# A change to a kernel

A Trainium2 kernel in raw Bass. Each change is traced through the code before it is run; then its result is given, and at the end why.

## The inputs

From the reference program:

~~~python
D_MODEL = 1024
BATCH = 1
SEQ = 256
DEPTH = 2
DEC_BATCH = 8
DEC_SEQ = 1
PAST_LEN = 1024
PAGE_SIZE = 128
CONV_W = D_MODEL // 4
CONV_K = 31
POOL_W = D_MODEL // 4
POOL_WINDOWS = (2, 4, 8, 16)
POOL_GROUPS = len(POOL_WINDOWS)
POOL_GW = POOL_W // POOL_GROUPS
POOL_BUF = max(POOL_WINDOWS) - 1
HEAD_DIM = 64
ATTN_W = D_MODEL - CONV_W - POOL_W
N_HEADS = ATTN_W // HEAD_DIM
N_KV_HEADS = 2
IDX_HEADS = 4
IDX_DIM = 64
INDEX_TOPK = 256
ROPE_THETA = 500000.0
ROPE_FRAC = 4
Q_BLOCK = 128
D_FF = 2816
D_MIX = CONV_W + POOL_W + ATTN_W
NORM_EPS = 1e-6
IN_SPLITS = (2 * CONV_W, POOL_W, ATTN_W, N_KV_HEADS * HEAD_DIM, N_KV_HEADS * HEAD_DIM,
             IDX_HEADS * IDX_DIM, IDX_DIM, IDX_HEADS)
D_IN = sum(IN_SPLITS)
kernel_name = 'hymba_conv_pool_dsa_decoder_step'
~~~

The reference program's inputs, by name, type and shape:

~~~text
x_prompt: float32 [1, 256, 1024]
x_sample: float32 [8, 1, 1024]
cache_k: float32 [2, 80, 128, 2, 64]
cache_v: float32 [2, 80, 128, 2, 64]
cache_kidx: float32 [2, 80, 128, 64]
state_conv: float32 [2, 8, 30, 256]
state_pool: float32 [2, 8, 15, 256]
page_table: int32 [8, 8]
ffn1_norm_pre: float32 [2, 1024]
ffn1_w_gate: float32 [2, 1024, 2816]
ffn1_w_up: float32 [2, 1024, 2816]
ffn1_w_down: float32 [2, 2816, 1024]
ffn1_norm_post: float32 [2, 1024]
mix_norm_pre: float32 [2, 1024]
w_in: float32 [2, 1024, 1860]
conv_dw: float32 [2, 31, 256]
conv_dw_bias: float32 [2, 256]
conv_ln_gain: float32 [2, 256]
conv_ln_bias: float32 [2, 256]
conv_pw: float32 [2, 256, 256]
pool_w: float32 [2, 4, 64, 64]
pool_scale: float32 [2, 256]
w_out: float32 [2, 1024, 1024]
mix_norm_post: float32 [2, 1024]
ffn2_norm_pre: float32 [2, 1024]
ffn2_w_gate: float32 [2, 1024, 2816]
ffn2_w_up: float32 [2, 1024, 2816]
ffn2_w_down: float32 [2, 2816, 1024]
ffn2_norm_post: float32 [2, 1024]
~~~

## The kernel

This version passes the check below. Parts that the changes do not touch are left out, as marked.

~~~python
from contextlib import ExitStack
import numpy as np
import concourse.bass as bass
from concourse import mybir
F32, F32R, I32 = mybir.dt.float32, mybir.dt.float32r, mybir.dt.int32
AL = mybir.AluOpType
ACT = mybir.ActivationFunctionType
AX = mybir.AxisListType
D, DFF, DEPTH = 1024, 2816, 2
NP, NB = 256, 8
NT = NP + NB
KD, KF = D // 128, DFF // 128
HD, NH, IH = 64, 8, 4
PAGE, NPG = 128, 8
PAST = PAGE * NPG
TOPK_P, TOPK_S = 64, 256
CK, PB = 31, 15
EPS = 1e-6
SCALE = HD ** -0.5
U_FFN = 3 * KF
N_IN, N_OUT = 16, 8
U_MIX = U_FFN
U_FFN2 = U_MIX + N_IN + N_OUT
UNITS = U_FFN2 + U_FFN
RAW, SPLIT, KV = 6, 3, 4
TAIL = 3
DIRECT = range(U_MIX + 9, U_MIX + 15)
SPARE = 3
assert (U_MIX + 15) % RAW == SPARE and UNITS % RAW == 0
PRE1, POST1, PREM, POSTM, PRE2, POST2, PRE1N = (8 * i for i in range(7))
DW = 56
DWB, LNG, LNB, PSC = DW + 2 * CK, DW + 2 * CK + 2, DW + 2 * CK + 4, DW + 2 * CK + 6
NPAR = PSC + 2
C_ID, C_PERM, C_DUP, C_DUPP, C_SWAP, C_ONE = (128 * i for i in range(6))
C_COS = 768
C_SIN = C_COS + NT
C_CNT = C_SIN + NT
C_CA0 = C_CNT + 2 * NT
C_CA1 = C_CA0 + 128
C_WIM = C_CA1 + 256
C_WXM = C_WIM + 32
C_OWN = C_WXM + 128
NCONST = C_OWN + 128
SHIFTS = (27, 23, 19, 15, 11, 7, 3, 0)
NS = PAST + 1
ORDER = (0, 1, 7, 2, 3, 4, 5, 6)
WARM = 9
BIG = 1e30
TAKEN = -2e38
SIGNALS = dict(
    w_hi=UNITS, w_lo=UNITS, unit_done=UNITS,
    gs=2 * KF, silu=2 * KF, us=2 * KF, mid=2 * KF, h_hi=2 * KF, h_lo=2 * KF,
    y_done=14, y_out=3, sq_post=24, y_sum=12, mm_post=3, rms_post=3, y_new=24, h_new=24,
    x_all=8, x_hi=24, x_lo=24, sq_pre=24, mm_pre=24, rms_pre=3, rstd=3,
# ... lines 55 to 65 left out
FIRST = dict(y_new=8, w_hi=3, w_lo=3, x_hi=8, x_lo=8, sq_pre=8, mm_pre=8, rms_pre=1, rstd=1,
             unit_done=1, gs=1, us=1, mid=1, h_lo=1)
def build(nc, xT, wts, par, cst, ptab, digits, kT, vC, kxT, scT, spT,
          yT, okT, ovT, okiT, ocP, ocS, opP, opS):
    ctx = ExitStack()
    with ctx:
        at = [nc.sbuf_base + 64 - nc.sbuf_base % 64]
        def place(name, shape, dt, where=at):
            n = 4 * int(np.prod(shape[1:]))
            t = nc.alloc_sbuf_tensor_at(name, shape, dt, offset=where[0])
            where[0] += -(-n // 32) * 32
            assert where[0] <= nc.sbuf_usable_end, (name, where[0])
            return t
# ... lines 79 to 88 left out
        s1 = [at[0] + 4 * KD * NT]
        h_hi = place("h_hi", [128, KF, NT], F32R)
        s1_end = at[0]
        s_whole = [at[0]]
        s2 = [at[0] + 4 * KD * NT]
        h_lo = place("h_lo", [128, KF, NT], F32R)
        s2_end = at[0]
        s_sq = [at[0]]
# ... lines 97 to 116 left out
        LA = place("LA", [128, 2 * 136], F32)
        LQ = place("LQ", [128, 4, 32], F32)
# ... lines 119 to 129 left out
        X = place("X", [128, NS], F32, s1)
# ... lines 131 to 142 left out
        Z = place("Z", [128, NS], F32)
# ... lines 144 to 179 left out
        PS = ctx.enter_context(nc.psum_tensor("PS", [128, 8, 512], F32))
        sem = {n: ctx.enter_context(nc.semaphore(n)) for n in SIGNALS}
        raw_full = [ctx.enter_context(nc.semaphore(f"raw_full{i}")) for i in range(RAW)]
        kv_full = [ctx.enter_context(nc.semaphore(f"kv_full{i}")) for i in range(KV)]
        result = ctx.enter_context(nc.semaphore("result"))
        vx_full = ctx.enter_context(nc.semaphore("vx_full"))
        vr_full = ctx.enter_context(nc.semaphore("vr_full"))
        vx_late = ctx.enter_context(nc.semaphore("vx_late"))
        layout = ctx.enter_context(nc.semaphore("layout"))
        setup, inputs, tables, pars_full, kx_full, state_full, stored = (
            ctx.enter_context(nc.semaphore(n))
# ... lines 191 to 196 left out
        CONV_BANKS = (3, 4, 5, 7)
        def at_layer(L, name, k):
            return L * SIGNALS[name] + (k + FIRST.get(name, 0))
        ffn_loop = (KF - 1) // 3
        @block.sync
        def _(sp):
            def unit(n, i=0):
                if n % UNITS - RAW in DIRECT:
                    sp.wait_ge(sem["unit_done"], FIRST["unit_done"] + n - RAW + 1)
                elif not isinstance(i, int) or n >= RAW:
                    sp.wait_ge(sem["w_hi"], i * RAW + (n - RAW + 1))
                    sp.wait_ge(sem["w_lo"], i * RAW + (n - RAW + 1))
                src = wts[n] if isinstance(i, int) else \
                    wts[bass.ds(i * RAW + n, 1)].rearrange("a p n -> p (a n)")
                sp.dma_start(raw[:, n % RAW, :], src).then_inc(raw_full[n % RAW], 16)
            def page(n):
                return sp.value_load(tab[0:1, n:n + 1] if isinstance(n, int) else tab[0:1, bass.ds(n, 1)], min_val=0, max_val=kT.shape[1] - 1)
            def cache(src, L, q, g, at):
                sp.dma_start(kv[:, q, bass.ds(g * PAGE, PAGE)] if not isinstance(g, int) else
                             kv[:, q, g * PAGE:g * PAGE + PAGE],
                             src[L, bass.ds(at, 1)].rearrange("b p n -> (b p) n")) \
                    .then_inc(kv_full[q], 16)
            def batch(src, L, q, places, name, k):
                sp.wait_ge(sem[name], at_layer(L, name, k))
                for g in range(NPG):
                    cache(src, L, q, g, places[g])
            def first_values(L, q, places):
                for g in range(NPG):
                    sp.dma_start(vx[:, q, g * PAGE:g * PAGE + PAGE],
                                 vC[L, bass.ds(places[2 * q][g], 1)].rearrange("b p n -> (b p) n")).then_inc(vx_full, 16)
            def spare_values(L, q, places):
                for g in range(NPG):
                    sp.dma_start(raw[:, SPARE + q, g * PAGE:g * PAGE + PAGE],
                                 vC[L, bass.ds(places[2 * q + 1][g], 1)].rearrange("b p n -> (b p) n")).then_inc(vr_full, 16)
# ... lines 231 to 240 left out
            sp.wait_ge(tables, 48)
            for L in range(DEPTH):
                n = L * UNITS + RAW
                places = {}
                def read(*sequences):
                    for b in sequences:
                        places[b] = [page(g + b * NPG) for g in range(NPG)]
                with sp.Fori(0, NPG) as g:
                    for j in range(RAW):
                        unit(n + j, g)
# ... lines 251 to 255 left out
                n += NPG * RAW
                with sp.Fori(0, NPG // 2) as i:
                    for j in range(RAW):
                        unit(n + j, i)
# ... lines 260 to 281 left out
                n = L * UNITS + U_FFN2
                last = (L + 1) * UNITS + (RAW if L + 1 < DEPTH else TAIL)
                with sp.Fori(0, (last - n) // RAW) as i:
                    for j in range(RAW):
                        unit(n + j, i)
                for n in range(last - (last - n) % RAW, last):
                    unit(n)
            for i, d in enumerate(ORDER):
                sp.wait_ge(sem["h_new"], at_layer(DEPTH - 1, "h_new", SIGNALS["h_new"] - KD + i + 1))
                sp.dma_start(yT[:, d, :], h[:, d, :]).then_inc(result, 16)
            sp.wait_ge(result, KD * 16)
        def raw_ready(e, L, u, i=0):
            e.wait_ge(raw_full[u % RAW], L * (16 * UNITS // RAW) + i * 16 + 16 * (u // RAW + 1))
        def split_free(e, L, u, i=0):
            back = SPLIT + (len(DIRECT) if u in range(DIRECT.stop, DIRECT.stop + SPLIT) else 0)
            e.wait_ge(sem["unit_done"], at_layer(L, "unit_done", i * RAW + (u - back + 1)))
        @block.scalar
        def _(act):
            def split(L, u, i=0):
                raw_ready(act, L, u, i)
                split_free(act, L, u, i)
                act.activation(w_hi[:, u % SPLIT, :], raw[:, u % RAW, :], ACT.Copy) \
                    .then_inc(sem["w_hi"], 1 + (len(DIRECT) if u == DIRECT.stop else 0))
            def warm(i, func):
                act.activation(junk[:, i:i + 1], epsb[:, 0:1], func)
            def pre(L, k0, gain, u):
                for i, d in enumerate(ORDER):
                    act.wait_ge(sem["h_new"], at_layer(L, "h_new", k0 + i + 1))
                    act.activation(x_hi[:, d, :], h[:, d, :], ACT.Copy,
                                   scale=pars[:, gain + d:gain + d + 1]).then_inc(sem["x_hi"], 1)
                    act.activation(sq[:, d, :], h[:, d, :], ACT.Square).then_inc(sem["sq_pre"], 1)
                split(L, u)
                act.wait_ge(sem["mm_pre"], at_layer(L, "mm_pre", k0 + KD))
                act.activation(rstd[:, :], PS[:, 7, 0:NT], ACT.Sqrt,
                               scale=1.0 / D, bias=epsb[:, 0:1]).then_inc(sem["rms_pre"], 1)
            def post(L, n, nxt):
                for d in range(KD):
                    if n == 1:
                        act.wait_ge(sem["unit_done"], at_layer(L, "unit_done", U_MIX + N_IN + d + 1))
                    elif d < KD - 1:
                        act.wait_ge(sem["y_done"], at_layer(L, "y_done", 7 * (n // 2) + d + 1))
                    else:
                        act.wait_ge(sem["unit_done"], at_layer(L, "unit_done", U_FFN if n == 0 else UNITS))
                    if d == 0:
                        act.activation(y[:, 0, :], PS[:, 0, 0:NT], ACT.Copy).then_inc(sem["y_out"], 1)
                    act.activation(sq[:, d, :], PS[:, d, 0:NT], ACT.Square).then_inc(sem["sq_post"], 1)
                split(L, (U_FFN, U_FFN2, UNITS)[n] + 1)
                act.wait_ge(sem["mm_post"], at_layer(L, "mm_post", n + 1))
                four, at = (1, 0) if n == 1 else (4, 1)
                act.activation(rstd_post[:, :], PS[:, 0, 0:NT], ACT.Sqrt,
                               scale=four / D, bias=epsb[:, at:at + 1]).then_inc(sem["rms_post"], 1)
                pre(L, 8 * n, nxt, (U_FFN, U_FFN2, UNITS)[n] + 2)
                warm(1 + n, ACT.Tanh if n == 0 else ACT.Silu)
            def ffn(L, u0, f0):
                def silu(f, i=0):
                    act.wait_ge(sem["gs"], at_layer(L, "gs", i * 3 + (f0 + f + 1)))
                    act.activation(gs[:, f % 3, :], gs[:, f % 3, :], ACT.Silu).then_inc(sem["silu"], 1)
                def hi(f, k, i=0):
                    act.wait_ge(sem["mid"], at_layer(L, "mid", i * 3 + (f0 + f + 1)))
                    out = h_hi[:, k, :] if isinstance(k, int) else h_hi[:, bass.ds(k, 1), :]
                    act.activation(out, us[:, f % 3, :], ACT.Copy).then_inc(sem["h_hi"], 1)
                silu(0)
                split(L, u0 + 3)
                with act.Fori(0, ffn_loop) as i:
                    for f in range(1, 4):
                        split(L, u0 + 2 * f + 2, i)
                        silu(f, i)
                        split(L, u0 + 2 * f + 3, i)
                        hi(f - 1, i * 3 + (f - 1), i)
                split(L, u0 + 46)
                hi(KF - 1, KF - 1)
                split(L, u0 + 47)
                with act.Fori(0, 3) as i:
                    for k in range(48, 54):
                        split(L, u0 + k, i)
                warm(4 + f0 // KF, ACT.Sqrt)
                split(L, u0 + 66)
            def mixer(L):
                u0 = U_MIX
                def tanh(c):
                    act.wait_ge(sem["chunk"], at_layer(L, "chunk", 5 + 2 * c))
                    act.activation(cg[:, c, :], cg[:, c, :], ACT.Tanh, scale=0.5).then_inc(sem["tanh"], 1)
                for m in range(3, 7):
                    split(L, u0 + m)
                tanh(0)
                split(L, u0 + 7)
                for n, (bank, out) in enumerate(((4, relu[:, 0:2, :]), (5, relu[:, 2:4, :]),
                                                 (6, relu0[:, 0:2, :]), (7, relu0[:, 2:4, :]))):
                    act.wait_ge(sem["idx_p"], at_layer(L, "idx_p", n + 1))
                    act.activation(
                        out, PS[:, bank, 0:out.shape[1] * out.shape[2]].rearrange("p (a b) -> p a b", a=2),
                        ACT.Relu, scale=SCALE).then_inc(sem["idx_relu"], 1)
                split(L, u0 + 8)
                tanh(1)
                act.wait_ge(sem["idx_d"], at_layer(L, "idx_d", 1))
                act.activation(rd[:, 0:PAST], PS[:, 4:6, :].rearrange("p a b -> p (a b)"), ACT.Relu, scale=SCALE)
                act.activation(rd[:, PAST:], PS[:, 6, 0:1], ACT.Relu, scale=SCALE).then_inc(sem["idx_dr"], 1)
                act.wait_ge(sem["idx_s"], at_layer(L, "idx_s", 1))
                act.activation(X[:, 0:PAST], PS[:, 4:6, :].rearrange("p a b -> p (a b)"), ACT.Copy)
                act.activation(X[:, PAST:], PS[:, 6, 0:1], ACT.Copy).then_inc(sem["idx_x"], 1)
                act.wait_ge(sem["v_t"], at_layer(L, "v_t", 1))
                act.activation(vn[:, :, :], PS[:, 6, 128:384].rearrange(
# ... lines 384 to 399 left out
                def exps(j):
                    act.wait_ge(sem["s_masked"], at_layer(L, "s_masked", j + 1))
                    for a in range(2):
                        for b, (lo, hi) in enumerate(((0, 256), (256, 384))):
                            t = sp_[:, j % 2, a, lo:hi]
                            ins = act.activation(t, t, ACT.Exp, scale=SCALE,
                                                 bias=spm[:, j % 2, 2 * a + b:2 * a + b + 1],
                                                 accum_out=sps[:, j % 2, 2 * a + b:2 * a + b + 1])
                    ins.then_inc(sem["p_exp"], 1)
# ... lines 409 to 431 left out
                for c in range(2):
                    ins = act.activation(cacc[:, c, :], cacc[:, c, :], ACT.Silu,
                                         scale=pars[:, LNG + c:LNG + c + 1], bias=pars[:, LNB + c:LNB + c + 1])
                ins.then_inc(sem["c_silu"], 1)
                act.wait_ge(sem["c_silu"], at_layer(L, "c_silu", 1))
                act.activation(cp_hi[:, :, :], cacc[:, :, :], ACT.Copy).then_inc(sem["c_hi"], 1)
                act.wait_ge(sem["p_st"], at_layer(L, "p_st", 1))
                act.activation(pTs[:, :, :].rearrange("p c (q r) -> p c q r", q=4),
                               PS[:, 6:8, :].rearrange("p a b -> p (a b)").rearrange(
                                   "p (c q x) -> p c q x", c=NPG, q=4)[:, :, :, 0:16], ACT.Copy).then_inc(sem["p_stc"], 1)
                act.wait_ge(sem["pool_y"], at_layer(L, "pool_y", 1))
                act.activation(pl_hi[:, :, :], pw[:, :, :], ACT.Copy).then_inc(sem["pl_hi"], 1)
                act.wait_ge(sem["c_out"], at_layer(L, "c_out", 1))
                act.activation(h_hi[:, 0:2, :], PS[:, 4:6, 0:NT], ACT.Copy).then_inc(sem["c_ohi"], 1)
                act.wait_ge(sem["unit_done"], at_layer(L, "unit_done", u0 + N_IN))
                for c in range(2):
                    ins = act.activation(h_hi[:, 2 + c, :], PS[:, 6 + c, 0:NT], ACT.Copy,
                                         scale=pars[:, PSC + c:PSC + c + 1])
                ins.then_inc(sem["pl_ohi"], 1)
                act.wait_ge(sem["v_used"], at_layer(L, "v_used", 2))
                for q in range(4):
                    ins = act.activation(osb[32 * q:32 * q + 8, :, :], PS[32 * q:32 * q + 8, 2:4, 0:128], ACT.Copy)
                ins.then_inc(sem["o_sc"], 1)
                split(L, u0 + 18)
                act.wait_ge(sem["o_ms"], at_layer(L, "o_ms", 1))
                act.activation(h_hi[:, 4:8, NP:], ms[:, :, :], ACT.Copy).then_inc(sem["o_shi"], 1)
                warm(0, ACT.Sqrt)
                for m in range(19, 25):
                    split(L, u0 + m)
            act.wait_ge(inputs, 48)
            act.wait_ge(setup, 1)
            for u in range(TAIL):
                act.wait_ge(raw_full[u], 16)
                act.activation(w_hi[:, u, :], raw[:, u, :], ACT.Copy).then_inc(sem["w_hi"], 1)
            for d in ORDER:
                act.activation(x_hi[:, d, :], h[:, d, :], ACT.Copy,
                               scale=pars[:, PRE1 + d:PRE1 + d + 1]).then_inc(sem["x_hi"], 1)
                act.activation(sq[:, d, :], h[:, d, :], ACT.Square).then_inc(sem["sq_pre"], 1)
            act.wait_ge(sem["mm_pre"], KD)
            act.activation(rstd[:, :], PS[:, 7, 0:NT], ACT.Sqrt, scale=1.0 / D,
                           bias=epsb[:, 0:1]).then_inc(sem["rms_pre"], 1)
            with act.Fori(0, DEPTH) as L:
                ffn(L, 0, 0)
                post(L, 0, PREM)
                mixer(L)
                post(L, 1, PRE2)
                ffn(L, U_FFN2, KF)
                post(L, 2, PRE1N)
        @block.vector
        def _(dve):
            tt, ts, stt = dve.tensor_tensor, dve.tensor_scalar, dve.scalar_tensor_tensor
            def split(L, u, i=0):
                raw_ready(dve, L, u, i)
                split_free(dve, L, u, i)
                dve.wait_ge(sem["w_hi"], L * UNITS + i * RAW + (u + 1))
                tt(w_lo[:, u % SPLIT, :], raw[:, u % RAW, :],
                    w_hi[:, u % SPLIT, :].bitcast(F32), AL.subtract) \
                    .then_inc(sem["w_lo"], 1 + (len(DIRECT) if u == DIRECT.stop else 0))
            def pre_lo(L, k, i, gain):
                d = ORDER[i]
                dve.wait_ge(sem["x_hi"], at_layer(L, "x_hi", k + i + 1))
                stt(x_lo[:, d, :], h[:, d, :], pars[:, gain + d:gain + d + 1],
                    x_hi[:, d, :].bitcast(F32), AL.mult, AL.subtract).then_inc(sem["x_lo"], 1)
            steps = [0]
            def step(L, ins):
                steps[0] += 1
                ins.then_inc(sem["step"], 1)
                return steps[0]
            def after(L, k):
                dve.wait_ge(sem["step"], at_layer(L, "step", k))
            def post(L, n, gain, nxt):
                for d in range(0, KD, 2):
                    dve.wait_ge(sem["sq_post"], at_layer(L, "sq_post", 8 * n + d + 2))
                    tt(sq[:, d, :], sq[:, d, :], sq[:, d + 1, :], AL.add).then_inc(sem["y_sum"], 1)
                split(L, (U_FFN, U_FFN2, UNITS)[n] + 1)
                dve.wait_ge(sem["rms_post"], at_layer(L, "rms_post", n + 1))
                after(L, step(L, dve.reciprocal(rstd_post[:, :], rstd_post[:, :])))
                for i in range(KD + 2):
                    if i < KD:
                        d = ORDER[i]
                        stt(y[:, d, :], PS[:, d, 0:NT] if d else y[:, d, :], pars[:, gain + d:gain + d + 1],
                            rstd_post[:, :], AL.mult, AL.mult).then_inc(sem["y_new"], 1)
                    if i > 1:
                        pre_lo(L, 8 * n, i - 2, nxt)
                split(L, (U_FFN, U_FFN2, UNITS)[n] + 2)
                dve.wait_ge(sem["rms_pre"], at_layer(L, "rms_pre", n + 1))
                dve.reciprocal(rstd[:, :], rstd[:, :]).then_inc(sem["rstd"], 1)
            def ffn(L, n, u0, f0):
                def gate(f, i=0):
                    dve.wait_ge(sem["unit_done"], at_layer(L, "unit_done", i * RAW + (u0 + 2 * f + 1)))
                    if not isinstance(i, int):
                        dve.wait_ge(sem["mid"], at_layer(L, "mid", i * 3 + (f0 + max(f - 2, 0))))
                    tt(gs[:, f % 3, :], PS[:, 2 * (f % 3), 0:NT], rstd[:, :], AL.mult).then_inc(sem["gs"], 1)
                def up(f, i=0):
                    dve.wait_ge(sem["unit_done"], at_layer(L, "unit_done", i * RAW + (u0 + 2 * f + 2)))
                    dve.wait_ge(sem["h_lo"], at_layer(L, "h_lo", i * 3 + (f0 + max(f - 2, 0))))
                    tt(us[:, f % 3, :], PS[:, 2 * (f % 3) + 1, 0:NT], rstd[:, :], AL.mult).then_inc(sem["us"], 1)
                def lo(f, k, i=0):
                    dve.wait_ge(sem["h_hi"], at_layer(L, "h_hi", i * 3 + (f0 + f + 1)))
                    if isinstance(k, int):
                        out, hi = h_lo[:, k, :], h_hi[:, k, :]
                    else:
                        out, hi = h_lo[:, bass.ds(k, 1), :], h_hi[:, bass.ds(k, 1), :]
                    tt(out, us[:, f % 3, :], hi.bitcast(F32), AL.subtract).then_inc(sem["h_lo"], 1)
                dve.wait_ge(sem["rstd"], at_layer(L, "rstd", n))
                gate(0)
                split(L, u0 + 3)
                up(0)
                with dve.Fori(0, ffn_loop) as i:
                    for f in range(1, 4):
                        split(L, u0 + 2 * f + 2, i)
                        gate(f, i)
                        split(L, u0 + 2 * f + 3, i)
                        lo(f - 1, i * 3 + (f - 1), i)
                        up(f, i)
                split(L, u0 + 46)
                lo(KF - 1, KF - 1)
                split(L, u0 + 47)
                with dve.Fori(0, 3) as i:
                    for k in range(48, 54):
                        split(L, u0 + k, i)
                split(L, u0 + 66)
            def mixer(L):
                u0 = U_MIX
                perms, ropes = [0], [0]
                def chunk(m, *outs):
                    dve.wait_ge(sem["unit_done"], at_layer(L, "unit_done", u0 + m + 1))
                    for n, (out, src, by) in enumerate(outs):
                        ins = stt(out, src, by[0], by[1], AL.mult, AL.mult)
                    ins.then_inc(sem["chunk"], 1)
                def plain(m, out):
                    chunk(m, (out, PS[:, 6 if m == 2 else m % 2, 0:NT], (1.0, rstd[:, :])))
                def rope(x, bank, own=None):
                    perms[0] += 1
                    dve.wait_ge(sem["perm"], at_layer(L, "perm", perms[0]))
                    tmp = rtmp[:, ropes[0] % 2, :]
                    if ropes[0] >= 2:
                        dve.wait_ge(sem["rope"], at_layer(L, "rope", ropes[0] - 1))
                    tt(tmp, PS[:, bank, 0:NT], con[:, C_SIN:C_SIN + NT], AL.mult)
                    b = step(L, tt(x, x if own is None else own, con[:, C_COS:C_COS + NT], AL.mult))
                    after(L, b)
                    ropes[0] += 1
                    tt(x, x, tmp, AL.add).then_inc(sem["rope"], 1)
                plain_cv = lambda m, c: chunk(m, (cv[:, c, :], PS[:, m % 2, 0:NT], (0.5, rstd[:, :])))
                def glu(c):
                    dve.wait_ge(sem["tanh"], at_layer(L, "tanh", c + 1))
                    if c == 0:
                        dve.wait_ge(state_full, L * 32 + 32)
                    stt(gp[:, c, CK - 1:], cg[:, c, 0:NP], 1.0, cv[:, c, 0:NP], AL.add, AL.mult)
                    stt(stc[:, c, :, CK - 1], cg[:, c, NP:], 1.0, cv[:, c, NP:], AL.add, AL.mult).then_inc(sem["glu"], 1)
                def add_heads(acc, r, c0, blk):
                    dve.wait_ge(sem["idx_relu"], at_layer(L, "idx_relu", 2 * blk + 2))
                    seen = con[:, c0:c0 + acc.shape[1]]
                    for hd in range(IH):
                        k = step(L, stt(acc[:, :], r[:, (hd % 2) * 2 + hd // 2, :],
                                        wi[:, 1 - blk, hd:hd + 1], seen, AL.mult, AL.add))
                        after(L, k)
                        seen = acc[:, :]
                def top8():
                    for work, top in ((wk1, best), (wk0, best0)):
                        dve.max(top[:, :], work[:, :])
                    dve.drain()
                    for work, top in ((wk1, best), (wk0, best0)):
                        dve.match_replace(work[:, :], top[:, :], work[:, :], TAKEN)
                    dve.drain()
# ... lines 597 to 599 left out
                def pooled(c):
                    dve.wait_ge(sem["unit_done"], at_layer(L, "unit_done", u0 + 13 + c + 1))
                    tt(xp[:, c, :], PS[:, (13 + c) % 2, 0:NT], rstd[:, :], AL.mult).then_inc(sem["chunk"], 1)
                def count_above_zero():
                    dve.wait_ge(sem["idx_x"], at_layer(L, "idx_x", 1))
                    dve.memset(prefix, 0)
                    return step(L, ts(Z[:, :], X[:, :], 0.0, 0.0, AL.is_ge, AL.add, accum_out=cnt))
                def signs(counted):
                    after(L, counted)
                    linked(ts(reach, cnt, float(TOPK_S), None, AL.is_ge))
                    ts(rank, reach, float(2 * TOPK_S - NS - 1), float(NS - TOPK_S + 1), AL.mult, AL.add)
                    linked(ts(sign, reach, 2.0, -1.0, AL.mult, AL.add))
                    linked(ts(Z[:, :], X[:, :], sign, None, AL.mult))
                def count(i):
                    at_least = trial if i else radi[:, 0:1]
                    linked(ts(ties[:, :], Z[:, :], at_least.bitcast(F32), 0.0, AL.is_ge, AL.add, accum_out=cnt))
                    tt(reach, cnt, rank, AL.is_ge).then_inc(sem["count"], 1)
                    if i == len(SHIFTS) - 1:
                        return step(L, tt(prefix, prefix, found, AL.bitwise_or))
                    if i:
                        linked(tt(prefix, prefix, found, AL.bitwise_or))
                    if i < len(SHIFTS) - 1:
                        return step(L, tt(ahead, prefix, radi[:, i + 1:i + 2], AL.bitwise_or))
# ... lines 623 to 747 left out
                def norm(j):
                    dve.wait_ge(sem["p_exp"], at_layer(L, "p_exp", j + 1))
                    after(L, step(L, dve.reciprocal(sps[:, j % 2, :], sps[:, j % 2, :])))
                    for b, (lo, hi) in enumerate(((0, 256), (256, 384))):
                        t = sp_[:, j % 2, :, lo:hi]
                        ins = tt(t, t, sps[:, j % 2, b:4:2].unsqueeze(2).to_broadcast([128, 2, hi - lo]), AL.mult)
                    ins.then_inc(sem["p_norm"], 1)
                def above():
                    linked(tt(thr, prefix.bitcast(F32), sign, AL.mult))
                    linked(ts(Z[:, :], X[:, :], thr, 0.0, AL.is_gt, AL.add, accum_out=cnt))
                    ts(room, cnt, -1.0, float(TOPK_S), AL.mult, AL.add)
                def equals():
                    linked(ts(equal[:, :], X[:, :], thr, None, AL.is_equal))
                    return step(L, dve.tensor_tensor_scan(ties[:, :], equal[:, :], equal[:, :], 0.0, AL.add, AL.bypass))
                def chosen(ranked):
                    after(L, ranked)
                    linked(stt(ties[:, :], ties[:, :], room, equal[:, :], AL.is_le, AL.mult))
                    return step(L, stt(Z[:, :], Z[:, :], -1.0, ties[:, :], AL.add, AL.add))
                def heads_out(j):
                    dve.wait_ge(sem["o_hi"], at_layer(L, "o_hi", j + 1))
                    tt(h_lo[:, 4 + j, 0:NP], PS[:, 1, 0:NP],
                        h_hi[:, 4 + j, 0:NP].bitcast(F32), AL.subtract).then_inc(sem["o_lo"], 1)
                def centred():
                    dve.wait_ge(sem["c_sum"], at_layer(L, "c_sum", 1))
                    for c in range(2):
                        ins = stt(cacc[:, c, :], PS[:, 6, 0:NT], -1.0 / 256, cacc[:, c, :], AL.mult, AL.add)
                    ins.then_inc(sem["c_cent"], 1)
                def normalized():
                    dve.wait_ge(sem["c_rms"], at_layer(L, "c_rms", 1))
                    linked(dve.reciprocal(crs[:, :], crs[:, :]))
                    for c in range(2):
                        ins = tt(cacc[:, c, :], cacc[:, c, :], crs[:, :], AL.mult)
                    ins.then_inc(sem["c_norm"], 1)
# ... lines 781 to 845 left out
                split(L, u0 + 18)
                dve.wait_ge(sem["o_st"], at_layer(L, "o_st", 1))
                after(L, step(L, tt(t2[:, :, :], PS[:, 3, 256:320].rearrange("p (a b) -> p a b", a=NH),
                                    av[:, NP:].unsqueeze(1).to_broadcast([128, NH, NB]), AL.mult)))
                for half in range(2):
                    rows = slice(64 * half, 64 * half + 64)
                    old = PS[rows, 7, 0:256].rearrange("p (s q r) -> p r q s", s=2, q=4)
                    pairs = lambda t: t.rearrange("p r (q s) -> p r q s", s=2)
                    ins = tt(pairs(ms[rows, :, :]), old[:, 4 * half:4 * half + 4, :, :],
                             pairs(t2[rows, 4 * half:4 * half + 4, :]), AL.add)
                ins.then_inc(sem["o_ms"], 1)
                dve.wait_ge(sem["o_shi"], at_layer(L, "o_shi", 1))
                tt(h_lo[:, 4:8, NP:], ms[:, :, :], h_hi[:, 4:8, NP:].bitcast(F32), AL.subtract).then_inc(sem["o_slo"], 1)
                for m in range(19, 25):
                    split(L, u0 + m)
            dve.memset(w4[:, :, :].rearrange("p a b -> p (a b)"), 0.0)
            dve.memset(LA[:, :], 0.0).then_inc(sem["unit_done"], 1)
            for t, name in ((LQ, "gs"), (gp, "us"), (pp, "mid"), (osb, "h_lo")):
                flat = t[:].rearrange("p a b -> p (a b)")
                dve.memset(flat, 0.0).then_inc(sem[name], 1)
            dve.memset(epsb[:, 0:1], EPS)
            dve.memset(epsb[:, 1:2], 4 * EPS).then_inc(setup, 1)
            dve.sem_inc(sem["y_new"], FIRST["y_new"])
            dve.wait_ge(inputs, 48)
            for u in range(TAIL):
                dve.wait_ge(raw_full[u], 16)
                dve.wait_ge(sem["w_hi"], u + 1)
                tt(w_lo[:, u, :], raw[:, u, :], w_hi[:, u, :].bitcast(F32), AL.subtract).then_inc(sem["w_lo"], 1)
            for i, d in enumerate(ORDER):
                dve.wait_ge(sem["x_hi"], i + 1)
                stt(x_lo[:, d, :], h[:, d, :], pars[:, PRE1 + d:PRE1 + d + 1],
                    x_hi[:, d, :].bitcast(F32), AL.mult, AL.subtract).then_inc(sem["x_lo"], 1)
            dve.wait_ge(sem["rms_pre"], 1)
            dve.reciprocal(rstd[:, :], rstd[:, :]).then_inc(sem["rstd"], 1)
            dve.wait_ge(layout, 256)
            owned = Z[:, 0:128].rearrange("p (u x q s) -> p q u s x", u=2, x=8, q=4)
            for q in range(4):
                dve.tensor_copy(con[:, C_OWN + 32 * q:C_OWN + 32 * q + 32].rearrange("p (u s x) -> p u s x", u=2, s=2),
                                owned[:, q])
            with dve.Fori(0, DEPTH) as L:
                ffn(L, 0, 0, 0)
                post(L, 0, POST1, PREM)
                mixer(L)
                post(L, 1, POSTM, PRE2)
                ffn(L, 2, U_FFN2, KF)
                post(L, 2, POST2, PRE1N)
                dve.sem_inc(sem["step"], SIGNALS["step"] - steps[0])
        @block.tensor
        def _(pe):
            def three(out, w, cols, hi, lo, start, stop):
                pe.matmul(out, w_hi[:, w, cols], hi, start=start, stop=False)
                pe.matmul(out, w_hi[:, w, cols], lo, start=False, stop=False)
                return pe.matmul(out, w_lo[:, w, cols], hi, start=False, stop=stop)
            def split_ready(L, u, i=0):
                pe.wait_ge(sem["w_lo"], L * UNITS + i * RAW + (u + 1))
            def col(k):
                return slice(128 * k, 128 * k + 128)
            def rows_by_k(out, u, xh, xl, each=None):
                for k in range(KD):
                    if each is not None:
                        each(k)
                    ins = three(out, u % SPLIT, col(k), xh[:, k, :], xl[:, k, :], k == 0, k == KD - 1)
                return ins
            def post_sums(L, n):
                pe.wait_ge(sem["y_out"], at_layer(L, "y_out", n + 1))
                for d in range(0, KD, 2):
                    pe.wait_ge(sem["y_sum"], at_layer(L, "y_sum", 4 * n + d // 2 + 1))
                    ins = pe.matmul(PS[:, 0, 0:NT], ones, sq[:, d, :], start=(d == 0), stop=(d == KD - 2))
                ins.then_inc(sem["mm_post"], 1)
                pe.wait_ge(tables, 48)
                pe.wait_ge(sem["rms_post"], at_layer(L, "rms_post", n + 1))
                for _ in range(WARM):
                    pe.matmul(PS[:, 0, NT:512], ones, con[:, C_COS:C_COS + 512 - NT], start=True, stop=True)
            def pre_sum(L, n, i):
                if i == 0:
                    pe.wait_ge(sem["y_new"], at_layer(L, "y_new", 8 * n + 3))
                pe.wait_ge(sem["sq_pre"], at_layer(L, "sq_pre", 8 * n + i + 1))
                pe.matmul(PS[:, 7, 0:NT], ones, sq[:, ORDER[i], :],
                          start=(i == 0), stop=(i == KD - 1)).then_inc(sem["mm_pre"], 1)
            def first_units(L, n, u0):
                split_ready(L, u0 + 1)
                for i, d in enumerate(ORDER):
# ... lines 928 to 934 left out
                    for part in range(2):
                        ins = pe.matmul(PS[:, part, 0:NT], w_hi[:, (u0 + part) % SPLIT, col(d)], x_lo[:, d, :],
                                        start=False, stop=(i == KD - 1))
                        if i == KD - 1:
                            ins.then_inc(sem["unit_done"], 1)
            def ffn(L, n, u0, f0):
                def gate_up(f, i=0):
                    for part in range(2):
                        u = u0 + 2 * f + part
                        split_ready(L, u, i)
                        pe.wait_ge(sem[("gs", "us")[part]], at_layer(L, ("gs", "us")[part], i * 3 + (f0 + max(f - 2, 0))))
                        ins = rows_by_k(PS[:, 2 * (f % 3) + part, 0:NT], u, x_hi, x_lo)
                        ins.then_inc(sem["unit_done"], 1)
                def down(k, at_k, i=0, order=range(KD), before={}, start=False, stop=False):
                    u = u0 + 2 * KF + k
                    split_ready(L, u, i)
                    pe.wait_ge(sem["h_lo"], at_layer(L, "h_lo", i * 6 + (f0 + k + 1)))
                    hi, lo = (t[:, at_k, :] if isinstance(at_k, int) else t[:, bass.ds(at_k, 1), :]
                              for t in (h_hi, h_lo))
                    for d in order:
                        if d in before:
                            pe.wait_ge(sem["us"], at_layer(L, "us", before[d]))
                        ins = three(PS[:, d, 0:NT], u % SPLIT, col(d), hi, lo, start, stop)
                        if stop and d < KD - 1:
                            ins.then_inc(sem["y_done"], 1)
                    ins.then_inc(sem["unit_done"], 1)
                first_units(L, n - 1, u0)
                with pe.Fori(0, ffn_loop) as i:
                    for f in range(1, 4):
                        gate_up(f, i)
                down(0, 0, order=(6, 7, 2, 3, 4, 5, 0, 1), start=True,
                     before={2: f0 + 20, 4: f0 + 21, 0: f0 + 22})
                with pe.Fori(0, 3) as i:
                    for k in range(1, 7):
                        down(k, i * 6 + k, i)
                for k in range(19, KF):
                    down(k, k, stop=(k == KF - 1))
            def mixer(L):
                u0 = U_MIX
                def unit(m, each=None):
                    split_ready(L, u0 + m)
                    if m > 2:
                        pe.wait_ge(sem["chunk"], at_layer(L, "chunk", m - 1))
                    rows_by_k(PS[:, 6 if m == 2 else m % 2, 0:NT], u0 + m, x_hi, x_lo, each).then_inc(sem["unit_done"], 1)
                def whole(m):
                    raw_ready(pe, L, u0 + m)
                    pe.wait_ge(sem["x_all"], at_layer(L, "x_all", KD))
                    pe.wait_ge(sem["chunk"], at_layer(L, "chunk", m - 1))
                    for k in range(KD):
                        ins = pe.matmul(PS[:, m % 2, 0:NT], raw[:, (u0 + m) % RAW, col(k)], x_all[:, k, :],
                                        start=(k == 0), stop=(k == KD - 1))
                    ins.then_inc(sem["unit_done"], 1)
                def perm(m, x, bank, which=C_PERM):
                    pe.wait_ge(sem["chunk"], at_layer(L, "chunk", m + 1))
                    return pe.matmul(PS[:, bank, 0:NT], con[:, which:which + 128], x, start=True, stop=True)
                def digit(i):
                    pe.wait_ge(sem["count"], at_layer(L, "count", i + 1))
                    pe.matmul(PS[:, 6, 448 + i:449 + i], con[:, C_OWN:C_OWN + 128], rad[:, 1:2],
                              start=True, stop=True).then_inc(sem["digit"], 1)
# ... lines 994 to 1007 left out
                def fold():
                    pe.wait_ge(sem["c_part"], at_layer(L, "c_part", 4))
                    for i in range(4):
                        ins = pe.matmul(PS[32 * i:32 * i + 32, 7, :], stack[:, :], cpart[:, i, :],
                                        start=True, stop=True)
                    ins.then_inc(sem["c_fold"], 1)
# ... lines 1014 to 1122 left out
                def channel_sum(t, name):
                    for c in range(2):
                        ins = pe.matmul(PS[:, 6, 0:NT], ones, t[:, c, :], start=(c == 0), stop=(c == 1))
                    ins.then_inc(sem[name], 1)
                def new_key():
                    for b in range(NB):
                        q, s = b // 2, b % 2
                        ins = pe.matmul(PS[32 * q:32 * q + 32, 2, 0:1], queries(s, q), ak[:, NP + b:NP + b + 1],
                                        start=(s == 0), stop=(s == 1))
                    ins.then_inc(sem["s_s"], 1)
# ... lines 1133 to 1190 left out
                                            source(s, q)[:, 128 * c:128 * c + 128], start=(c == 0), stop=(c == NPG - 1))
                    ins.then_inc(sem["v_used"], 1)
                values(0)
                split_ready(L, u0 + 15)
                w = (u0 + 15) % SPLIT
                pe.wait_ge(sem["c_lo"], at_layer(L, "c_lo", 1))
                for c in range(2):
                    for k in range(2):
                        ins = three(PS[:, 4 + c, 0:NT], w, col(2 * k + c), cp_hi[:, k, :], cp_lo[:, k, :],
                                    k == 0, k == 1)
                ins.then_inc(sem["c_out"], 1)
                pe.wait_ge(sem["pl_lo"], at_layer(L, "pl_lo", 1))
                for c in range(2):
                    ins = three(PS[:, 6 + c, 0:NT], w, col(4 + c), pl_hi[:, c, :], pl_lo[:, c, :], True, True)
                ins.then_inc(sem["unit_done"], 1)
                values(1)
                def half_out(o, first):
                    split_ready(L, u0 + N_IN + o)
                    for k in (range(4) if first else range(4, KD)):
                        ins = three(PS[:, o, 0:NT], (u0 + N_IN + o) % SPLIT, col(k), h_hi[:, k, :], h_lo[:, k, :],
                                    k == 0, k == KD - 1)
                    return ins
                pe.wait_ge(sem["c_olo"], at_layer(L, "c_olo", 1))
                pe.wait_ge(sem["pl_olo"], at_layer(L, "pl_olo", 1))
                half_out(0, True)
                pe.wait_ge(sem["o_sc"], at_layer(L, "o_sc", 1))
                for c in range(2):
                    ins = pe.transpose(PS[:, 7, 128 * c:128 * c + 128], osb[:, c, :], ident)
                ins.then_inc(sem["o_st"], 1)
                half_out(1, True)
                pe.wait_ge(sem["o_lo"], at_layer(L, "o_lo", 4))
                pe.wait_ge(sem["o_slo"], at_layer(L, "o_slo", 1))
                half_out(0, False).then_inc(sem["unit_done"], 1)
                half_out(1, False).then_inc(sem["unit_done"], 1)
                for o in range(2, KD):
                    split_ready(L, u0 + N_IN + o)
                    ins = rows_by_k(PS[:, o, 0:NT], u0 + N_IN + o, h_hi, h_lo)
                    ins.then_inc(sem["unit_done"], 1)
            pe.wait_ge(inputs, 48)
            with pe.Fori(0, DEPTH) as L:
                ffn(L, 0, 0, 0)
                post_sums(L, 0)
                mixer(L)
                post_sums(L, 1)
                ffn(L, 2, U_FFN2, KF)
                post_sums(L, 2)
            for i, d in enumerate(ORDER):
                if i == 0:
                    pe.wait_ge(sem["y_new"], at_layer(DEPTH, "y_new", 3 - KD))
                pe.wait_ge(sem["sq_pre"], DEPTH * SIGNALS["sq_pre"] + i + 1)
                pe.matmul(PS[:, 7, 0:NT], ones, sq[:, d, :],
                          start=(i == 0), stop=(i == KD - 1)).then_inc(sem["mm_pre"], 1)
        @block.gpsimd
        def _(pool):
            def ffn(L, f0):
                def mid(f, i=0):
                    pool.wait_ge(sem["silu"], at_layer(L, "silu", i * 3 + (f0 + f + 1)))
                    pool.wait_ge(sem["us"], at_layer(L, "us", i * 3 + (f0 + f + 1)))
                    pool.tensor_tensor(us[:, f % 3, :], gs[:, f % 3, :], us[:, f % 3, :], AL.mult).then_inc(sem["mid"], 1)
                mid(0)
                with pool.Fori(0, ffn_loop) as i:
                    for f in range(1, 4):
                        mid(f, i)
            def add(L, n):
                for i, d in enumerate(ORDER):
                    pool.wait_ge(sem["y_new"], at_layer(L, "y_new", 8 * n + i + 1))
                    pool.tensor_tensor(h[:, d, :], h[:, d, :], y[:, d, :], AL.add).then_inc(sem["h_new"], 1)
            replica = digits.rearrange("(u x q s) k -> u q s x k", u=2, x=8, q=4)
            owner = cst[0:NB, C_OWN:C_OWN + 128].rearrange("(q s) n -> q s n", s=2)
            for q in range(4):
                for u in range(2):
                    rows = slice(32 * q + 16 * u, 32 * q + 16 * u + 16)
                    pool.dma_start(radi[rows, 0:len(SHIFTS)], replica[u, q]).then_inc(layout, 16)
                    pool.dma_start(Z[rows, 0:128],
                                   owner[q].unsqueeze(1).to_broadcast([2, 8, 128])).then_inc(layout, 16)
            pool.wait_ge(setup, 1)
            with pool.Fori(0, DEPTH) as L:
                pool.dma_start(stc[:, :, :, 0:CK - 1], scT[bass.ds(L, 1)].rearrange("a p c b k -> p (a c) b k")) \
                    .then_inc(state_full, 16)
                pool.dma_start(stp[:, :, :, 0:PB], spT[bass.ds(L, 1)].rearrange("a p c b k -> p (a c) b k")) \
                    .then_inc(state_full, 16)
                ffn(L, 0)
                add(L, 0)
                for i, d in enumerate(ORDER):
                    pool.wait_ge(sem["h_new"], at_layer(L, "h_new", i + 1))
                    pool.tensor_tensor(x_all[:, d, :], h[:, d, :],
                                       pars[:, PREM + d:PREM + d + 1].to_broadcast([128, NT]), AL.mult).then_inc(sem["x_all"], 1)
                out = lambda t: t[bass.ds(L, 1)].rearrange("a p n -> (a p) n")
                out4 = lambda t: t[bass.ds(L, 1)].rearrange("a p c b k -> p (a c) b k")
                pool.wait_ge(sem["glu"], at_layer(L, "glu", 2))
                pool.dma_start(ocP[bass.ds(L, 1)].rearrange("a p c k -> p (a c) k"), gp[:, :, NP:]).then_inc(stored, 16)
                pool.dma_start(out4(ocS), stc[:, :, :, 1:]).then_inc(stored, 16)
                pool.wait_ge(tables, 48)
                pool.wait_ge(sem["stack"], at_layer(L, "stack", 1))
                pool.wait_ge(sem["idx_d"], at_layer(L, "idx_d", 1))
                for c in range(2):
                    pool.tensor_tensor(dgw[:, c, :, :],
                                       stack[:, :].unsqueeze(1).to_broadcast([128, CK, 32]),
                                       pars[:, DW + CK * c:DW + CK * c + CK].unsqueeze(2).to_broadcast([128, CK, 32]),
                                       AL.mult).then_inc(sem["diag"], 1)
                pool.wait_ge(sem["rope"], at_layer(L, "rope", 4))
                pool.dma_start(out(okT), ak[:, :]).then_inc(stored, 16)
                pool.dma_start(out(ovT), av[:, :]).then_inc(stored, 16)
                pool.wait_ge(sem["unit_done"], at_layer(L, "unit_done", U_MIX + N_IN - 1))
                pool.dma_start(out(okiT), ki[0:64, :]).then_inc(stored, 16)
                with pool.Fori(0, NPG) as g:
                    for q in (1, 2, 3):
                        at = pool.value_load(tab[0:1, bass.ds(g + 2 * q * NPG, 1)], min_val=0, max_val=kT.shape[1] - 1)
                        pool.dma_start(vx[:, q, bass.ds(g * PAGE, PAGE)],
                                       vC[bass.ds(L, 1), bass.ds(at, 1)].rearrange("a b p n -> (a b p) n")) \
                            .then_inc(vx_late, 16)
                pool.wait_ge(sem["pool_c"], at_layer(L, "pool_c", 1))
                pool.dma_start(opP[bass.ds(L, 1)].rearrange("a p c k -> p (a c) k"), pp[:, :, NP:]).then_inc(stored, 16)
                pool.dma_start(out4(opS), stp[:, :, :, 1:]).then_inc(stored, 16)
                add(L, 1)
                pool.wait_ge(stored, L * 112 + 112)
                ffn(L, KF)
                add(L, 2)
                pool.wait_ge(sem["x_lo"], at_layer(L, "x_lo", 24))
                pool.dma_start(pars[:, :], par[bass.ds(L + 1, 1)].rearrange("a p n -> (a p) n")).then_inc(pars_full, 16)
                pool.wait_ge(pars_full, L * 16 + 16)
def _units(w):
    k, n = w.shape[0] // 128, w.shape[1] // 128
    return w.reshape(k, 128, n, 128).transpose(2, 1, 0, 3).reshape(n, 128, k * 128)
# ... lines 1315 to 1348 left out
def _digits():
    row = np.arange(128, dtype=np.int32) // NB
    return np.stack([row << s if s else row >> 1 for s in SHIFTS], axis=1).astype(np.int32)
def kernel(**inputs):
    import concourse.bacc as bacc
    from concourse.bass_utils import run_bass_kernel_spmd as run
    a = {k: np.asarray(v) for k, v in inputs.items()}
    n_phys = a["cache_k"].shape[1]
    wts = np.zeros((DEPTH * UNITS + TAIL, 128, 1024), np.float32)
    order = [np.arange(1536, 1664), np.arange(1664, 1792), None]
    order += [np.arange(128 * c, 128 * c + 128) for c in (0, 2, 1, 3)]
# ... lines 1360 to 1363 left out
    mixed = np.concatenate([np.arange(512)] + [512 + o - 768 for o in order[9:13]])
    for layer in range(DEPTH):
        u = layer * UNITS
        for n, first in (("ffn1", u), ("ffn2", u + U_FFN2)):
            wts[first:first + 2 * KF:2] = _units(a[n + "_w_gate"][layer])
            wts[first + 1:first + 2 * KF:2] = _units(a[n + "_w_up"][layer])
            wts[first + 2 * KF:first + U_FFN] = a[n + "_w_down"][layer].reshape(KF, 128, D)
        w_in = a["w_in"][layer]
        for m, cols in enumerate(order):
# ... lines 1373 to 1382 left out
    col = lambda v: v.reshape(-1, 128).T
    par = np.zeros((DEPTH + 1, 128, NPAR), np.float32)
    for layer in range(DEPTH):
        nxt = min(layer + 1, DEPTH - 1)
        parts = [col(a[n][layer]) for n in ("ffn1_norm_pre", "ffn1_norm_post", "mix_norm_pre", "mix_norm_post",
                                            "ffn2_norm_pre", "ffn2_norm_post")]
# ... lines 1389 to 1393 left out
    arrays = dict(
        xT=x.reshape(NT, KD, 128).transpose(2, 1, 0), wts=wts, par=par, cst=_constants(),
        ptab=a["page_table"].reshape(1, NB * NPG), digits=_digits(),
        kT=a["cache_k"].reshape(DEPTH, n_phys, PAGE, 128).transpose(0, 1, 3, 2),
        vC=a["cache_v"].reshape(DEPTH, n_phys, PAGE, 128),
        kxT=a["cache_kidx"].transpose(0, 1, 3, 2),
        scT=a["state_conv"].reshape(DEPTH, NB, CK - 1, 2, 128).transpose(0, 4, 3, 1, 2),
        spT=a["state_pool"].reshape(DEPTH, NB, PB, 2, 128).transpose(0, 4, 3, 1, 2))
    arrays = {k: np.ascontiguousarray(v) for k, v in arrays.items()}
    outs = dict(yT=(128, KD, NT), okT=(DEPTH, 128, NT), ovT=(DEPTH, 128, NT), okiT=(DEPTH, 64, NT),
                ocP=(DEPTH, 128, 2, CK - 1), ocS=(DEPTH, 128, 2, NB, CK - 1),
                opP=(DEPTH, 128, 2, PB), opS=(DEPTH, 128, 2, NB, PB))
    nc = bacc.Bacc("TRN2", target_bir_lowering=False, num_devices=1)
    args = [nc.dram_tensor("in_" + n, v.shape, mybir.dt.from_np(v.dtype), kind="ExternalInput").ap()
            for n, v in arrays.items()]
    args += [nc.dram_tensor("out_" + n, s, F32, kind="ExternalOutput").ap() for n, s in outs.items()]
# ... lines 1410 to 1412 left out
    yy = g["yT"].transpose(2, 1, 0).reshape(NT, D)
    k, v = (g[n].transpose(0, 2, 1).reshape(DEPTH, NT, 2, HD) for n in ("okT", "ovT"))
    ki = g["okiT"].transpose(0, 2, 1)
    hist_p = lambda t: t.transpose(0, 3, 2, 1).reshape(DEPTH, 1, t.shape[3], 256)
    hist_s = lambda t: t.transpose(0, 3, 4, 2, 1).reshape(DEPTH, NB, t.shape[4], 256)
    c = np.ascontiguousarray
    return (c(yy[:NP].reshape(1, NP, D)), c(yy[NP:].reshape(NB, 1, D)),
            c(k[:, :NP].reshape(DEPTH, 1, NP, 2, HD)), c(v[:, :NP].reshape(DEPTH, 1, NP, 2, HD)),
            c(ki[:, :NP].reshape(DEPTH, 1, NP, HD)), c(hist_p(g["ocP"])), c(hist_p(g["opP"])),
            c(k[:, NP:].reshape(DEPTH, NB, 1, 2, HD)), c(v[:, NP:].reshape(DEPTH, NB, 1, 2, HD)),
            c(ki[:, NP:].reshape(DEPTH, NB, 1, HD)), c(hist_s(g["ocS"])), c(hist_s(g["opS"])))
~~~

## The check

Each version is built for the chip and then run in the instruction-level simulator with its race detector on. The run must end, and the outputs must be finite and agree with the reference within bounds. A version can fail by a data race, a semaphore race, a deadlock, NaN or inf, wrong values, a read of memory that it has not written, or a refusal by the build. The simulator fills memory that was never written with NaN and refuses most reads of bytes that still belong to an earlier tile.

## Change 1, to the kernel above

~~~diff
--- before.py
+++ after.py
@@ -331,7 +331,8 @@
                 act.activation(rstd_post[:, :], PS[:, 0, 0:NT], ACT.Sqrt,
                                scale=four / D, bias=epsb[:, at:at + 1]).then_inc(sem["rms_post"], 1)
                 pre(L, 8 * n, nxt, (U_FFN, U_FFN2, UNITS)[n] + 2)
-                warm(1 + n, ACT.Tanh if n == 0 else ACT.Silu)
+                if n == 0:
+                    warm(3, ACT.Tanh)
             def ffn(L, u0, f0):
                 def silu(f, i=0):
                     act.wait_ge(sem["gs"], at_layer(L, "gs", i * 3 + (f0 + f + 1)))
@@ -340,8 +341,9 @@
                     act.wait_ge(sem["mid"], at_layer(L, "mid", i * 3 + (f0 + f + 1)))
                     out = h_hi[:, k, :] if isinstance(k, int) else h_hi[:, bass.ds(k, 1), :]
                     act.activation(out, us[:, f % 3, :], ACT.Copy).then_inc(sem["h_hi"], 1)
+                split(L, u0 + 3)
+                warm(1 + f0 // KF, ACT.Silu)
                 silu(0)
-                split(L, u0 + 3)
                 with act.Fori(0, ffn_loop) as i:
                     for f in range(1, 4):
                         split(L, u0 + 2 * f + 2, i)
@@ -470,7 +472,7 @@
             act.wait_ge(sem["mm_pre"], KD)
             act.activation(rstd[:, :], PS[:, 7, 0:NT], ACT.Sqrt, scale=1.0 / D,
                            bias=epsb[:, 0:1]).then_inc(sem["rms_pre"], 1)
-            with act.Fori(0, DEPTH) as L:
+            for L in range(DEPTH):
                 ffn(L, 0, 0)
                 post(L, 0, PREM)
                 mixer(L)
@@ -534,8 +536,8 @@
                         out, hi = h_lo[:, bass.ds(k, 1), :], h_hi[:, bass.ds(k, 1), :]
                     tt(out, us[:, f % 3, :], hi.bitcast(F32), AL.subtract).then_inc(sem["h_lo"], 1)
                 dve.wait_ge(sem["rstd"], at_layer(L, "rstd", n))
+                split(L, u0 + 3)
                 gate(0)
-                split(L, u0 + 3)
                 up(0)
                 with dve.Fori(0, ffn_loop) as i:
                     for f in range(1, 4):
@@ -882,7 +884,8 @@
             for q in range(4):
                 dve.tensor_copy(con[:, C_OWN + 32 * q:C_OWN + 32 * q + 32].rearrange("p (u s x) -> p u s x", u=2, s=2),
                                 owned[:, q])
-            with dve.Fori(0, DEPTH) as L:
+            for L in range(DEPTH):
+                steps[0] = 0
                 ffn(L, 0, 0, 0)
                 post(L, 0, POST1, PREM)
                 mixer(L)
@@ -1227,7 +1230,7 @@
                     ins = rows_by_k(PS[:, o, 0:NT], u0 + N_IN + o, h_hi, h_lo)
                     ins.then_inc(sem["unit_done"], 1)
             pe.wait_ge(inputs, 48)
-            with pe.Fori(0, DEPTH) as L:
+            for L in range(DEPTH):
                 ffn(L, 0, 0, 0)
                 post_sums(L, 0)
                 mixer(L)
@@ -1264,7 +1267,7 @@
                     pool.dma_start(Z[rows, 0:128],
                                    owner[q].unsqueeze(1).to_broadcast([2, 8, 128])).then_inc(layout, 16)
             pool.wait_ge(setup, 1)
-            with pool.Fori(0, DEPTH) as L:
+            for L in range(DEPTH):
                 pool.dma_start(stc[:, :, :, 0:CK - 1], scT[bass.ds(L, 1)].rearrange("a p c b k -> p (a c) b k")) \
                     .then_inc(state_full, 16)
                 pool.dma_start(stp[:, :, :, 0:PB], spT[bass.ds(L, 1)].rearrange("a p c b k -> p (a c) b k")) \
~~~

### Trace

1. The diff, hunk by hunk.
 - (a) ACT `post`: `warm(1 + n, Tanh or Silu)` becomes `warm(3, ACT.Tanh)` for n == 0 only. It touches `junk` columns.
 - (b) ACT `ffn`: `split(L, u0 + 3)` moves ahead of `silu(0)`, with `warm(1 + f0 // KF, ACT.Silu)` between them. It touches `w_hi` slot 0, raw slot 3, `junk` columns 1 and 2, and `w_hi`, `unit_done`, `gs`.
 - (c) ACT layer loop: `Fori` becomes Python `range`.
 - (d) DVE `ffn`: `split(L, u0 + 3)` moves ahead of `gate(0)`. It touches `w_lo` slot 0, `w_hi`, `w_lo`, `gs`.
 - (e) DVE layer loop: `range`, with `steps[0] = 0`. It touches `step`.
 - (f) PE layer loop: `range`.
 - (g) Pool layer loop: `range`. `bass.ds(L, 1)` now gets an integer.

2. Hunk (a): does a `junk` column go outside the tile, or meet another access? The passing code writes columns 1, 2, 3 (`warm(1 + n, ...)`), 4, 5 (`warm(4 + f0 // KF, ...)`) and 0. The new code writes 3 in `post` n = 0, 1 and 2 in the two `ffn` calls, 4 and 5, and 0. The set is the same and each column is written once per layer, by ACT only. A rewrite comes a layer later on the same engine, with many completion waits between. The input `epsb[:, 0:1]` is written by DVE before `.then_inc(setup, 1)`, a signal on the memset of the other column.
 - Is the first memset, `epsb[:, 0:1]`, covered by that signal? ACT's first `Sqrt` already reads the same column after `act.wait_ge(setup, 1)` and a chain through `w_lo`, `x_lo` and PE. The new first warm lies later still: it follows a wait on `unit_done`, which PE raises after DVE's later work. The Trainium skill's ScalarE page also says that the compiler back end places a table load before each activation that needs one, so dropping or moving a warm changes time and not values. Closed.

3. Hunk (b), layer 0, u0 = 0. `split(0, 3)` does `raw_ready`: `raw_full[3]` >= 16. `split_free` has back = 3, because 3 is not in range(81, 84), so it waits `unit_done` >= 1 + (3 - 3 + 1) = 2 with FIRST 1: unit 0 is done. The write goes to `w_hi[:, 0, :]`, last read by unit 0's matmuls and by DVE's `w_lo` of unit 0. Both precede unit 0's completion. Nothing overwrites early.
 - Second call, u0 = U_FFN2 = 90: u = 93, slot 0, raw slot 3. The wait is `unit_done` >= layer base + 1 + 91, so unit 90 is done. The counts match the previous position exactly.

4. Could (b) with (d) form a cycle? The ACT order is split(u0+3), warm, silu(0). The DVE order is wait `rstd`, split(u0+3), gate(0), up(0).
 - ACT split needs raw data and unit u0 from PE.
 - PE's `first_units` needs `split_ready(L, u0 + 1)` and x data. Units u0, u0+1 and u0+2 were split earlier, in the prologue or in `post` ((U_FFN2)+1 and +2). Part of `first_units` is left out, but its printed tail raises `unit_done` twice.
 - The old `gate(0)` also waited for `unit_done` u0+1, so PE had to finish unit u0 before DVE could raise `gs`. The new split waits for the same count.
 - DVE split waits `w_hi` >= u0 + 4. That comes from ACT's split, now ahead of `silu(0)`, so it does not need `gs`. Then gate(0) raises `gs` and silu(0) runs.
 The chain is PE unit u0, ACT split, DVE split, gate, silu. No back edge. Had only the DVE side moved, ACT would have waited for `gs` while DVE waited for `w_hi`; both moved, so that cycle is absent.

5. Does SP bring raw unit u0+3 without needing gate or silu? `unit(n)` for n = 93 waits only `w_hi` and `w_lo` >= 88, reached during the mixer splits (88, 89 are its last two). For layer 1, unit 159 is inside `last = UNITS + RAW = 162`, loaded at layer 0's end. In layer 0, `n = L * UNITS + RAW` means the loop starts at 6; the loads of 0 to 5 are in lines left out and are not altered. Closed.

6. Does moving DVE's split loosen the order of PSUM reads? `gate(0)` still waits `unit_done` >= u0+1 and reads bank 0; `up(0)` waits u0+2. PE rewrites bank 0 only at f = 3, behind `gs` >= f0+1. `rstd` is still awaited ahead of `gate(0)` by `dve.wait_ge(sem["rstd"], ...)`. The increment totals of `w_hi`, `w_lo` and `gs` are unchanged. Inside the loop f = 1 starts with u0+4 and the last trip (i = 6, f = 3) ends on units 18+8 = 26+18 = u0+44 and u0+45, and u0+46 follows. u0+3 is split once per engine, so the sequence is still 3, 4, 5 and so on.

7. Hunk (e): with unrolling, does `steps` run on? The passing code traced the body once, so `steps[0]` began at 0 and the pad was `SIGNALS["step"] - steps[0]`. Without a reset, layer 1 would ask for L * S + (steps of both layers) and pad negatively if those steps exceed S. `steps[0] = 0` at each layer's head removes that: layer 0 gives k steps plus S - k; layer 1 waits S + 1 onwards. Is the pad ordered behind the last step? `post` n = 2 does `after(L, step(L, dve.reciprocal(...)))`, so the last step is awaited before `dve.sem_inc`. VectorE's queue is strict FIFO per the Trainium skill's TensorE page, so earlier steps have completed as well by count. Closed.

8. Other trace-time state: `perms, ropes = [0], [0]` are created inside `mixer(L)`, so each layer restarts at 0, matching `at_layer(L, "perm", perms[0])`. Parts of `mixer` are left out; the printed counters are local.

9. Hunks (c) and (f): with integer L, `at_layer` gives plain integers, and `L * (16 * UNITS // RAW)` = 0 or 416. The dynamic wait values are those of the old loop's two trips. Inner loops keep register `i` and the `isinstance(i, int)` tests look at `i`, not L. SP already runs `for L in range(DEPTH)` with inner `Fori`, the same helper `at_layer` and its own `unit`, so the mix of an integer layer and a register index is a form the printed code uses. PE's tail uses DEPTH, not L.

10. Hunk (g): `scT[bass.ds(L, 1)]`, `par[bass.ds(L + 1, 1)]` and `vC[bass.ds(L, 1), bass.ds(at, 1)]` now carry an integer start. Is that refused? The language equates a tile slice of an integer with a plain slice, and a start of 0 or 1 with length 1 keeps the dimension that `rearrange` folds. `par` has DEPTH + 1 = 3 rows, so index 2 is in bounds. The lambdas `out` and `out4` read L at call time, inside the same trip. `stored` reaches 112 and 224 and `state_full` 32 and 64, as before. The remaining doubt is only the builder's handling of an integer in `bass.ds`; SP takes care to branch on it in places, which is not evidence of refusal.

11. Weighing: no fault was found. The riskiest new access is the early `split(L, u0 + 3)` into slot 0, closed by `split_free`'s wait for unit u0 and by ACT and DVE having moved together. The unroll's hazard is the step count, closed by `steps[0] = 0`. The forecast is a pass, with a small residue for unseen lines and `bass.ds` on integers.

Verdict before the run: it passes the check (chance of passing: 88 in 100).

### Result

The version passed the check. It also gave the right result on a Trainium2 chip.

## Why change 1 passed

A near version deadlocked:

~~~text
DeadlockException: Deadlock detected!
simulate(): machine quiescent with 41 timeline(s) still parked — deadlock:
  core 0 I-11226: parked on SemWait { wait: SyncWait { sync_type: semaphore, id: 115, ant_name: Some("y_new"), wait_mode: sem_ge_imm, wait_value: Some(33), wait_reg: None }, receive_overhead_ns: 35 }
  core 0 I-1739: parked on SemWait { wait: SyncWait { sync_type: semaphore, id: 100, ant_name: Some("w_hi"), wait_mode: sem_ge_reg, wait_value: None, wait_reg: Some("SP_tmp_1736") }, receive_overhead_ns: 0 }
[cut]
~~~

From that version to this one:

~~~diff
--- before.py
+++ after.py
@@ -886,4 +886,5 @@
                                 owned[:, q])
             for L in range(DEPTH):
+                steps[0] = 0
                 ffn(L, 0, 0, 0)
                 post(L, 0, POST1, PREM)
~~~

The easiest place to break was the DVE step counter once the layer loop became Python. `steps` is a trace-time list, and `after(L, k)` waits for `at_layer(L, "step", k)`, which already adds `L * SIGNALS["step"]`. With `steps[0] = 0` at each layer's head, layer 0 ends at exactly `SIGNALS["step"]` through the closing `dve.sem_inc`, and layer 1 counts from one again.

The near version differs only by lacking that line. Call the steps of one layer k. In layer 1 the first step is in `post(L, 0, POST1, PREM)`, the reciprocal of `rstd_post`. It raises `step` to `SIGNALS["step"]` + 1, while its wait asks for `SIGNALS["step"]` + k + 1, so DVE parks and writes no `y`.

The message fits: I-11226 waits for `y_new` 33, which is 24 + 8 + 1, the wait of Pool's `add(L, 0)` for its first column in layer 1. The `w_hi` waiter is likely SP, stalled behind ACT. The DVE wait itself is not among the printed timelines. The rule comes from the code: a count scaled by the layer must restart with the layer.

The trace in hindsight. The forecast was right. Step 7 decided it: it named the missing reset as the hazard and the line that removes it.

Step 4: "in the prologue or in `post`" is false for unit 90, which the mixer's `range(19, 25)` splits, and for unit 156, which `split(L, u0 + 66)` splits. Step 5: "88, 89 are its last two" is false; they are 89 and 90. Step 6: "18+8 = 26+18" is a wrong sum; trip 6 gives 36 + 8 = 44 and 36 + 9 = 45. None changes the finding.

Step 7's "pads negatively" rests on the left-out value of `SIGNALS["step"]`, and the near run stopped before any such pad. The result settles step 10's doubt about integers in `bass.ds`.

To carry over. When a device loop over layers is unrolled in Python, check every trace-time counter whose value feeds a wait already offset by the layer, and confirm that it restarts at each layer.
